# A change to a kernel

A Trainium2 kernel in raw Bass. Each change is traced through the code before it is run; then its result is given, and at the end why.

## The inputs

From the reference program:

~~~python
D_MODEL = 1024
BATCH = 1
SEQ = 512
DEPTH = 2
CHUNK = 64
HEAD_DIM = 64
ATT_HEADS = 6
ATT_WIDTH = ATT_HEADS * HEAD_DIM
ATT_LEFT_CHUNKS = 8
ATT_BAND = (ATT_LEFT_CHUNKS + 1) * CHUNK
REL_CLIP = 128
CONV_WIDTH = D_MODEL // 4
CONV_KERNEL = 31
RET_HEADS = 6
RET_WIDTH = RET_HEADS * HEAD_DIM
D_MIX = ATT_WIDTH + CONV_WIDTH + RET_WIDTH
D_IN = 3 * ATT_WIDTH + 2 * CONV_WIDTH + 4 * RET_WIDTH
SPLITS = (ATT_WIDTH, 2 * ATT_WIDTH, 3 * ATT_WIDTH,
          3 * ATT_WIDTH + 2 * CONV_WIDTH,
          3 * ATT_WIDTH + 2 * CONV_WIDTH + RET_WIDTH,
          3 * ATT_WIDTH + 2 * CONV_WIDTH + 2 * RET_WIDTH,
          3 * ATT_WIDTH + 2 * CONV_WIDTH + 3 * RET_WIDTH)
D_FF = 4 * D_MODEL
ROPE_BASE = 10000.0
EPS = 1e-6
NEG_INF = -1e30
DEPTH_2 = 1
ATTN_PATTERNS = ((128, 1), (512, 4), (2048, 16))
N_PATTERNS = 3
HEADS_PER_PATTERN = 4
N_ATTN_HEADS = N_PATTERNS * HEADS_PER_PATTERN
ATTN_WIDTH = N_ATTN_HEADS * HEAD_DIM
Q_BLOCK = 128
REL_BUCKETS = 32
def setup_inputs(seed=0):
    out = dict(first_inputs(seed))
    for name, value in second_inputs(seed + 1).items():
        if name != "x":
            out[name + "_2"] = value
    return out
def setup_inputs(seed=0):
    import zlib
    import numpy as np
    out = dict(_drawn_inputs(seed))
    spreads = {}
    factors = {'norm_mlp_pre': 3.026,
     'norm_mlp_post': 3.213,
     'conv_ln_g': 3.414,
     'conv_ln_b': 3.704,
     'ffn1_norm_2': 8.0,
     'mix_norm_2': 8.0,
     'ssm_a_re_2': 64.0,
     'ssm_a_im_2': 58.008,
     'ssm_log_dt_2': 64.0,
     'ssm_b_re_2': 64.0,
     'ssm_b_im_2': 64.0,
     'ssm_c_re_2': 64.0,
     'ssm_c_im_2': 64.0,
     'rel_table_2': 2.776,
     'mem_norm_2': 8.0,
     'ffn2_norm_2': 24.754,
     'final_norm_2': 8.006}
    for name, (base, spread) in spreads.items():
        noise = np.random.default_rng([zlib.crc32(name.encode()), seed]).standard_normal(out[name].shape)
        drawn = base * np.exp(spread * noise) if base else spread * noise
        out[name] = __import__('jax').numpy.asarray(drawn.astype(out[name].dtype))
    for name, factor in factors.items():
        out[name] = (out[name] * factor).astype(out[name].dtype)
    return out
~~~

## The kernel

This version passes the check below. Parts that the changes do not touch are left out, as marked.

~~~python
from contextlib import ExitStack
import concourse.bass as bass
import numpy as np
from concourse import mybir
F32 = mybir.dt.float32
F32R = mybir.dt.float32r
I32 = mybir.dt.int32
ALU = mybir.AluOpType
ACT = mybir.ActivationFunctionType
AX_X = mybir.AxisListType.X
P = 128
SEQ = 512
TOKT = SEQ // P
DM = 1024
KD = DM // P
DEPTH = 2
HD = 64
# ... lines 18 to 36 left out
SSM_W = 512
SSM_G = 16
SSM_N = 64
STILES = SSM_W // SSM_G * SSM_N // P
# ... lines 41 to 50 left out
WCOLS = 256
# ... lines 52 to 54 left out
class Piece:
    def __init__(self, rows, cols, w, kt, kind, src="", group=None, narrow=False):
        self.rows, self.cols, self.w, self.kt, self.kind, self.src = rows, cols, w, kt, kind, src
        self.group, self.narrow = group, narrow
def number(*parts):
# ... lines 60 to 68 left out
        b.tiles = b.w // P if b.kind == "feat" else (MEMT if b.src == "w_kv" else TOKT)
# ... lines 70 to 80 left out
    for b in pieces:
        b.t0 = sum(groups[:b.g])
        b.bank = 0 if b.narrow else 2 * (b.g % 2)
        if b.first:
            banks = [b.bank + (m if b.kind == "feat" else m // 2) for m in range(b.tiles)]
            b.need = [last_tile[q] for q in banks]
            for m, q in enumerate(banks):
                last_tile[q] = b.t0 + m + 1
# ... lines 89 to 100 left out
ONCE = Turn()
def layer_pieces():
    out = []
    a = ATT_W
    def feat(c0, c1):
        for c in range(c0, c1, WCOLS):
            out.append(Piece(0, c, min(WCOLS, c1 - c), KD, "feat", "w_in"))
    def tok(c0, c1):
        for c in range(c0, c1, WCOLS):
            out.append(Piece(0, c, min(WCOLS, c1 - c), KD, "tok", "w_in"))
    feat(3 * a, 3 * a + 2 * CONV_W)
    feat(0, 2 * a)
    tok(2 * a, 3 * a)
    r = 3 * a + 2 * CONV_W
    feat(r, r + 2 * RET_W)
    tok(r + 2 * RET_W, r + 3 * RET_W)
    feat(r + 3 * RET_W, r + 4 * RET_W)
    for c in range(0, DM, WCOLS):
        out.append(Piece(0, c, WCOLS, KD, "feat", "w_out"))
    for half in range(2):
        for j in range(8):
            out.append(Piece(0, half * 2048 + j * WCOLS, WCOLS, KD, "feat", "w_up"))
        for j in range(4):
            for kb in range(2):
                out.append(Piece(half * 2048 + kb * KB, j * WCOLS, WCOLS, KD, "feat", "w_down",
# ... lines 126 to 128 left out
def third_pieces():
    out, start = [], {}
    def ffn(name):
        start[name + "_up"] = len(out)
        for j in range(F2 // WCOLS):
            for c in (0, F2):
                out.append(Piece(0, c + j * WCOLS, WCOLS, KD, "feat", name + "_in"))
        start[name + "_down"] = len(out)
        for j in range(DM // WCOLS):
            k0 = 0
            for kt in FFN_PARTS:
                out.append(Piece(k0 * P, j * WCOLS, WCOLS, kt, "feat", name + "_down", group=(name, j)))
# ... lines 141 to 143 left out
    for c in range(0, 512, WCOLS):
        out.append(Piece(0, c, WCOLS, KD, "feat", "w_kv"))
    start["mv"] = len(out)
    for c in range(512, 1024, WCOLS):
        out.append(Piece(0, c, WCOLS, KD, "tok", "w_kv"))
    col = 0
    for name, width, kind in (("u", SSM_W, "feat"), ("q", A2, "feat"), ("k", A2, "feat"), ("v", A2, "tok"),
# ... lines 151 to 157 stand in the diff
        for c in range(0, DM, WCOLS):
            out.append(Piece(0, col + g * DM + c, WCOLS, KD, "feat", "w_in2", narrow=narrow))
    start["glu"] = len(out)
    for c in range(0, DM, WCOLS):
        out.append(Piece(0, DM + c, WCOLS, 4, "feat", "w_glu"))
        out.append(Piece(0, c, WCOLS, 4, "feat", "w_glu"))
    start["attn_up"] = len(out)
    for c in range(0, DM, WCOLS):
        out.append(Piece(0, c, WCOLS, 2, "feat", "w_attn_up"))
    start["xattn_up"] = len(out)
    for c in range(0, DM, WCOLS):
        out.append(Piece(0, c, WCOLS, 4, "feat", "w_xattn_up"))
    start["w_out2"] = len(out)
    for c in range(0, DM, WCOLS):
        out.append(Piece(0, c, WCOLS, KD, "feat", "w_out2"))
    ffn("ffn2")
    return out, start
def build(nc, ins, outs):
    A = ins
    third_part, AT2 = third_pieces()
    plan = number(*(layer_pieces() for _ in range(DEPTH)), third_part)
    n1 = (len(plan) - len(third_part)) // DEPTH
    plan2 = plan[DEPTH * n1:]
    with ExitStack() as ctx:
# ... lines 182 to 190 left out
        h_hi = at("h_hi", [P, KD, SEQ], F32R, 64)
        h_lo = at("h_lo", [P, KD, SEQ], F32R, 80)
# ... lines 193 to 195 left out
        CZ = OZ + 16
        ident = at("ident_sb", [P, P], F32, CZ)
# ... lines 198 to 200 left out
        rs = at("rs", [P, SEQ], F32, CZ + 2)
        pars = [at("par_sb", [P, 128], F32, CZ + 4), at("par_b", [P, 128], F32, CZ + 7)]
        tiny = at("tiny", [P, 64], F32, CZ + 4.5)
        inverse = tiny[:, 32:32 + TOKT]
# ... lines 205 to 208 left out
        av = at("av", [P, TOKT, ATT_W], F32, FZ + 12)
        rv = at("rv", [P, TOKT, RET_W], F32, FZ + 18)
# ... lines 211 to 238 left out
        s_ps = [ctx.enter_context(nc.psum_tensor(f"score{i}", [P, SEQ], F32)) for i in range(2)]
        t_ps = ctx.enter_context(nc.psum_tensor("turned", [P, SEQ], F32))
        o_ps = ctx.enter_context(nc.psum_tensor("mixed", [P, SEQ], F32))
# ... lines 242 to 251 left out
        S = {n: sem(n) for n in names}
# ... lines 253 to 265 left out
        def round_block(act, n, t=ONCE):
# ... lines 267 to 273 left out
            act.activation(w_hi[:, b.slot, 0:size], w_raw[:, b.slot, 0:size], ACT.Copy).then_inc(S["w_rounded"], 1)
# ... lines 275 to 282 left out
        def product(pe, b, hi, lo, t=ONCE, ready=None, k0=None, width=SEQ, tokens=None, between=None, halfway=None, tile_ready=None, each=None):
            tokens = tokens or (lambda m: lambda a: a[:, m * P:(m + 1) * P])
            pe.wait_ge(S["w_rest"], t.n(b.n + 1))
            k0 = b.k0 if k0 is None else k0
            wh, wl = view(w_hi, b), view(w_lo, b)
            for m in range(b.tiles):
                if b.first and b.need[m]:
                    pe.wait_ge(S["g_free"], t.t(b.need[m]))
                for k in range(b.kt):
                    if ready is not None and m == 0:
                        pe.wait_ge(S["h_ready"], ready + k + 1)
                    if tile_ready is not None and m == 0:
                        pe.wait_ge(tile_ready[0], tile_ready[1] + k0 + k + 1)
                    if b.kind == "feat":
                        c = slice(m * P, (m + 1) * P)
                        dst = bank[b.bank + m][:, 0:width]
                        h, r = tile_in(hi, k0 + k), tile_in(lo, k0 + k)
                        trio = ((wh[:, k, c], h), (wh[:, k, c], r), (wl[:, k, c], h))
                    else:
                        pick = tokens(m)
                        dst = bank[b.bank + m // 2][:, (m % 2) * 256:(m % 2) * 256 + b.w]
                        h, r = pick(hi[:, k, :]), pick(lo[:, k, :])
                        trio = ((h, wh[:, k, :]), (h, wl[:, k, :]), (r, wh[:, k, :]))
                    for j, (lhs, rhs) in enumerate(trio):
                        mm = pe.matmul(dst, lhs, rhs, start=b.first and k == 0 and j == 0,
                                       stop=b.last and k == b.kt - 1 and j == 2)
                    if halfway and k == b.kt // 2 - 1:
                        halfway(m)
                    if each and k < b.kt - 1:
                        each(m, k)
                mm.then_inc(S["units"], 1)
                if each:
                    each(m, b.kt - 1)
                if between:
                    between(m)
        def tile_in(a, k):
            return a[k] if isinstance(a, list) else a[:, k, :]
        def partial(pe, b, hi, lo, ks, ready=None):
# ... lines 321 to 323 left out
            for k in ks:
                if ready is not None:
                    pe.wait_ge(S["h_ready"], ready + k + 1)
                for m in range(b.tiles):
# ... lines 328 to 333 left out
                    mm = pe.matmul(dst, wl[:, k, c], hi[:, k, :], start=False, stop=k == b.kt - 1)
                    if k == b.kt - 1:
                        mm.then_inc(S["units"], 1)
# ... lines 337 to 340 left out
        def norm_squares(act, i, src, sq, wait=None, tiles=range(KD)):
            for k in tiles:
                if wait is not None:
                    act.wait_ge(wait[0], wait[1] + k + 1)
                act.activation(sq[:, k, :], src[:, k, :], ACT.Square).then_inc(S["squares"], 1)
        def norm_add(pe, i, sq, k, n=SEQ):
            pe.wait_ge(S["squares"], KD * (i - 1) + k + 1)
            mm = pe.matmul(o_ps[:, 0:n], ones[:], sq[:, k, :], start=k == 0, stop=k == KD - 1)
            if k == KD - 1:
                mm.then_inc(S["norm_sum"], 1)
# ... lines 351 to 365 left out
        def norm_turn(pe, lay):
            pe.wait_ge(S["rs_ready"], 1 + 4 * lay)
            for q in range(TOKT):
                mm = pe.matmul(o_ps[:, q:q + 1], rs[0:1, P * q:P * q + P], ones[0:1, 0:1], start=True, stop=True)
            mm.then_inc(S["norm_turned"], 1)
        def log_and_exp(act):
            act.preload_act_table_set("natural_log_exp_and_others")
        def norm_rooted(act, i, n=SEQ):
            act.wait_ge(S["norm_sum"], i)
            act.activation(rs[:, 0:n], o_ps[:, 0:n], ACT.Ln, scale=1.0 / DM, bias=eps_c[:, 0:1]).then_inc(S["norm_log"], 1)
            act.wait_ge(S["norm_log"], i)
            act.activation(rs[:, 0:n], rs[:, 0:n], ACT.Exp, scale=-0.5).then_inc(S["rs_ready"], 1)
        def norm_turned(dve, lay):
            dve.wait_ge(S["norm_turned"], lay + 1)
            dve.tensor_scalar(inverse, o_ps[:, 0:TOKT], 1.0, None, ALU.mult).then_inc(S["norm_inv"], 1)
        def norm_scale(dve, i, k, src, dst, gain, n=SEQ):
# ... lines 382 to 385 left out
        def split_hi(act, j, src, wait_sem, wait_base, hi=h_hi):
            for k in range(KD):
                act.wait_ge(wait_sem, wait_base + k + 1)
                act.activation(hi[:, k, :], src[:, k, :], ACT.Copy).then_inc(S["norm_hi"], 1)
# ... lines 390 to 397 left out
        def raw_hi(act, k, gain):
            act.activation(h_hi[:, k, :], x_sb[:, k, :], ACT.Copy, scale=gain[:, k:k + 1]).then_inc(S["norm_hi"], 1)
# ... lines 400 to 421 left out
        def opening(pe, pair, i, sq, ready, order=OPENING, turned=None):
            waited = 0
            for at in order:
# ... lines 425 to 429 left out
                else:
# ... lines 431 to 437 left out
                    for m in range(b.tiles):
# ... lines 439 to 444 left out
                        mm = pe.matmul(dst, wl[:, k, c], h_hi[:, k, :], start=False, stop=k == KD - 1)
                        if k == KD - 1:
                            mm.then_inc(S["units"], 1)
# ... lines 448 to 471 left out
            return 2 * b.tiles if b.kind == "feat" else b.tiles
# ... lines 473 to 491 left out
        def begin_sync(sp):
# ... lines 493 to 499 left out
            sp.dma_start(ident[:], A["c_ident"]).then_inc(consts_in, 16)
# ... lines 501 to 506 left out
            for dst, src in ((head_ones, "c_head_ones"), (swap, "c_swap")):
                sp.dma_start(dst[:], A[src]).then_inc(more_consts_in, 16)
# ... lines 509 to 547 left out
        def layer_tensor(pe, lay):
# ... lines 549 to 551 left out
            def layer_norm_mean(j):
                mat, tiles, _ = LN[j]
                for q, m in enumerate(tiles):
                    mm = pe.matmul(t_ps[:], mat[:], out_sb[:, m, :], start=q == 0, stop=q == len(tiles) - 1)
                mm.then_inc(S["ln_mean"], 1)
            def layer_norm_var(j):
                mat, tiles, _ = LN[j]
                pe.wait_ge(S["ln_sq_s"], cnt("ln_sq_s", sum(len(LN[q][1]) for q in range(j + 1))))
                for q, m in enumerate(tiles):
                    mm = pe.matmul(t_ps[:], mat[:], sq_tile(m), start=q == 0, stop=q == len(tiles) - 1)
# ... lines 562 to 574 left out
            def turn(s):
# ... lines 576 to 581 left out
                for j in range(q + 1):
                    mm = pe.transpose(t_ps[:, P * j:P * j + P], probs[:, s % 4, P * j:P * j + P], ident[:])
                mm.then_inc(S["turned_ps"], 1)
            def mix(s):
# ... lines 586 to 590 left out
                for j in range(q + 1):
                    mm = pe.matmul(o_ps[r, P * q:P * q + P], av[:, j, HD * h:HD * h + HD],
# ... lines 593 to 651 left out
            def pair_var(j):
                pe.wait_ge(S["ln_sq_s"], cnt("ln_sq_s", 2 + j))
                for q in range(TOKT):
                    mm = pe.matmul(t_ps[:, 2 * q:2 * q + 2], ret_sq[:, j - 1, P * q:P * q + P],
                                   head_ones[:, 0:P:HD], start=True, stop=True)
                mm.then_inc(S["ln_var"], 1)
            def pair_spread(j):
                pe.wait_ge(S["ret_inv"], cnt("ret_inv", j))
                for q in range(TOKT):
                    for head in range(2):
                        one = pair_inverse[:, 2 * q + head:2 * q + head + 1].broadcast_to([P, HD])
                        mm = pe.matmul(t_ps[HD * head:HD * head + HD, P * q:P * q + P], one, ident[:],
# ... lines 664 to 758 left out
        def layer_scalar(act, lay):
# ... lines 760 to 767 left out
            def evacuate(b, dst):
                for m in range(b.tiles):
                    act.wait_ge(S["units"], b.u0 + (m + 1 if b.kind == "feat" else m // 2 * 2 + 2))
                    if b.kind == "feat":
                        act.activation(dst(m), tile_of(b, m), ACT.Copy).then_inc(S["g_free"], 1)
                    else:
                        act.activation(dst(m), tile_of(b, m), ACT.Copy, scale=inverse[:, m:m + 1]).then_inc(S["g_free"], 1)
# ... lines 775 to 780 left out
            def layer_norm_root(j):
                act.wait_ge(S["ln_var"], cnt("ln_var", j + 1))
                to, src = (pair_inverse, t_ps[:, 0:2 * TOKT]) if j else (conv_rs, t_ps[:])
                act.activation(to, src, ACT.Ln, scale=1.0 / LN[j][2], bias=eps_c[:, 0:1]).then_inc(S["ln_root"], 1)
                act.wait_ge(S["ln_root"], cnt("ln_root", j + 1))
                act.activation(to, to, ACT.Exp, scale=-0.5).then_inc(S["ret_inv" if j else "conv_inv"], 1)
            def evacuate_one(b, m, dst):
                act.wait_ge(S["units"], b.u0 + (m + 1 if b.kind == "feat" else m // 2 * 2 + 2))
                if b.kind == "feat":
                    act.activation(dst, tile_of(b, m), ACT.Copy).then_inc(S["g_free"], 1)
                else:
                    act.activation(dst, tile_of(b, m), ACT.Copy, scale=inverse[:, m:m + 1]).then_inc(S["g_free"], 1)
            def softmax(i):
# ... lines 794 to 799 left out
                if 2 <= i <= N_ATT + 1:
# ... lines 801 to 805 left out
                    act.activation(probs_t[:, p % 2, 0:P * (q + 1)], t_ps[:, 0:P * (q + 1)],
                                   ACT.Copy).then_inc(S["turned"], 1)
                if i >= 3 and (i - 2) % (2 * TOKT) == 0:
                    pair = (i - 2) // (2 * TOKT)
                    act.wait_ge(S["mixed_ps"], cnt("mixed_ps", 2 * TOKT * pair))
                    act.activation(out_sb[:, pair - 1, :], o_ps[:], ACT.Copy).then_inc(S["att_out"], 1)
            round_block(act, plan1[1].n + 2)
            for m in range(2):
                act.wait_ge(S["g_free"], plan1[1].t0 + m + 1)
# ... lines 815 to 853 left out
            def split_mixed(k):
                act.activation(h_hi[:, k, :], out_sb[:, k, :], ACT.Copy).then_inc(S["norm_hi"], 1)
            act.wait_ge(S["act_own"], cnt("act_own", 2))
            act.wait_ge(S["att_out"], cnt("att_out", 3))
            for p in range(PAIRS):
                act.wait_ge(S["ret_mix"], cnt("ret_mix", 2 * TOKT * (p + 1)))
                act.activation(out_sb[:, 5 + p, :], ret_bank[p][:], ACT.Copy).then_inc(S["ret_out"], 1)
# ... lines 861 to 872 left out
            for b in plan1[W_OUT:W_OUT + 4]:
                for m in range(2):
# ... lines 875 to 877 left out
                    act.activation(out_sb[:, k, :], tile_of(b, m), ACT.Copy).then_inc(S["g_free"], 1)
# ... lines 879 to 882 left out
            def squared(b, i, t, half):
                j = b.i - UP[half]
                for m in range(2):
                    act.wait_ge(S["g_free"], t.t(b.t0 + m + 1))
                    act.activation(tt[:, 2 * j + m, :], tt[:, 2 * j + m, :], ACT.Square).then_inc(S["f_sq"], 1)
                for m in range(2):
                    act.wait_ge(S["f_sq"], cnt("f_sq", 16 * half + i * 4 + (2 * j + m + 1)))
                    act.activation(f_hi[:, i * 4 + (2 * j + m), :], tt[:, 2 * j + m, :],
                                   ACT.Copy).then_inc(S["f_hi_s"], 1)
# ... lines 892 to 900 left out
            act.wait_ge(S["g_free"], plan1[DOWN[0]].t0)
            with act.Fori(0, 2) as i:
                t = Turn(i, dn=4, du=8, dt=4)
                for b in plan1[DOWN[0]:DOWN[0] + 4]:
                    if b.last:
                        for m in range(2):
                            act.wait_ge(S["units"], t.u(b.u0 + m + 1))
                            act.activation(out_sb[:, i * 4 + (b.i - DOWN[0]) // 2 * 2 + m, :],
                                           tile_of(b, m), ACT.Copy).then_inc(S["g_free"], 1)
# ... lines 910 to 920 left out
                    norm_squares(act, N0 + 3, out_sb, sq_f, wait=(S["g_free"], last_down), tiles=(k, k + 1))
            norm_squares(act, N0 + 3, out_sb, sq_f, wait=(S["g_free"], last_down), tiles=(KD - 2, KD - 1))
            norm_rooted(act, N0 + 3)
            split_x(act, N0 + 4, sq_f, next_gain, (S["x_done"], cnt("x_done", KD)))
        def layer_vector(dve, lay, step):
# ... lines 926 to 934 left out
            for b, dst in ((plan1[0], ca[:, :, PAD:PAD + SEQ]), (plan1[1], cg)):
                for m in range(2):
                    dve.wait_ge(S["units"], b.u0 + m + 1)
                    dve.tensor_tensor(dst[:, m, :], tile_of(b, m), rs[:], ALU.mult).then_inc(S["g_free"], 1)
# ... lines 939 to 970 left out
            def pair_scale(j):
# ... lines 972 to 974 left out
                dve.tensor_tensor(tile, tile, t_ps[:], ALU.mult).then_inc(S["ret_scaled"], 1)
# ... lines 976 to 1031 left out
            for s, (h, j) in enumerate(rsteps):
                size = SEQ - P * j
                if h == 4 and j == 0:
                    dve.wait_ge(S["ret_mix"], cnt("ret_mix", 2 * TOKT))
# ... lines 1036 to 1069 left out
            def activated(b, i, t, half):
                j = b.i - UP[half]
                dve.wait_ge(S["g_free"], t.t(b.t0))
# ... lines 1073 to 1116 left out
        v2 = at("v2", [P, TOKT, A2], F32, FZ + 48)
# ... lines 1118 to 1123 left out
        bc = at("bc", [P, 4, STILES * SSM_G], F32, FZ + 60)
        bbar = at("bbar", [P, 4, STILES * SSM_G], F32, FZ + 64)
# ... lines 1126 to 1133 left out
        x_kept = nc.dram_tensor("x_kept", [P, KD, SEQ], F32, kind="Internal").ap()
        state = at("state", [P, 2, 2, SEQ], F32, 48)
        z_sin = at("z_sin", [P, 2, 2, SEQ], F32, 56)
        sp_ = at("state_par", [P, 24, STILES], F32, CZ + 5.5)
# ... lines 1138 to 1149 left out
        gates_kept = nc.dram_tensor("gates_kept", [2, P, KD, SEQ], F32, kind="Internal").ap()
# ... lines 1151 to 1153 left out
        keep1 = [rs[:], spare_bc[:]]
        keep2 = [rs[:], spare_x[:, 0, :], spare_x[:, 1, :], spare_end[:]]
        glu_b_t, glu_a_t = [rs[:], spare_end[:]], [spare_x[:, 0, :], spare_x[:, 1, :]]
# ... lines 1157 to 1168 left out
        gate1 = [q2[:, j, :] for j in (1, 3, 5)] + [k2[:, j, :] for j in range(1, 6)]
        gate2_t = at("gate2_t", [P, KD, SEQ], F32, FZ + 60)
        gate2 = [gate2_t[:, j, :] for j in range(KD)]
        mix_sq = at("mix_sq", [P, KD, SEQ], F32, FZ + 60)
        gains2 = {n: par2[:, 8 * i:8 * i + 8] for i, n in enumerate(("ffn1", "mem", "mix", "ffn2", "final"))}
        a_re, a_im, log_dt = (par2[:, 40 + 16 * i:56 + 16 * i] for i in range(3))
# ... lines 1175 to 1181 stand in the diff
                  "g2_hi", "g2_s", "final_s", "stored"]
        S.update({n: sem(n) for n in names2})
        n_up, n_down = F2T, F2T - 2
        first_q = AT2["q"]
# ... lines 1186 to 1199 stand in the diff
        NX = len(xsteps)
        LATER = 2 * PATTERNS * TOKT
        N_ALL = NX + N2
        YS_AT = NX + 8
        spill = [S[f"spill{q}"] for q in range(4)]
# ... lines 1205 to 1207 left out
        for n in range(N_ALL + 3):
            steps_at.setdefault(beats[n * len(beats) // (N_ALL + 3)], []).append(n)
# ... lines 1210 to 1217 left out
        def third_sync(sp):
# ... lines 1219 to 1233 left out
            sp.wait_ge(S["g_free"], plan2[AT2["mk"]].t0)
            sp.dma_start(x_kept, x_sb[:]).then_inc(S["x_kept_s"], 16)
            def keep(b, m):
# ... lines 1237 to 1239 left out
                sp.wait_ge(S["g_free"], b.t0 + m + 1)
# ... lines 1241 to 1243 left out
            for b in plan2[AT2["gate1"]:AT2["gate0"]]:
# ... lines 1245 to 1250 left out
                if b.i == AT2["gate2"]:
                    sp.wait_ge(S["y_s"], 4)
# ... lines 1253 to 1278 left out
        def third_tensor(pe):
            cnt = counts(DEPTH)
            N0 = 1 + 4 * DEPTH
            def ffn(name, g_base, i0, sq, ready):
                up, down = AT2[name + "_up"], AT2[name + "_down"]
                opening(pe, plan2[up:up + 2], i0, sq, ready)
                with pe.Fori(0, 10) as i:
                    for b in plan2[up + 2:up + 4]:
                        product(pe, b, h_hi, h_lo, Turn(i, dn=2, du=4, dt=4))
                for i in range(2):
                    for b in plan2[down:down + 8]:
                        product(pe, b, g_hi, g_lo, Turn(i, dn=8, du=16, dt=4),
# ... lines 1291 to 1293 left out
                            for k in range(KD):
                                norm_add(pe, N0 + 1, mem_t, k, MEM)
            ffn("ffn1", 0, N0, sq_f, cnt("h_ready", 0))
            for b in plan2[AT2["mk"]:AT2["u"]]:
                product(pe, b, m_hi, m_lo, ready=cnt("h_ready", KD) if b.i == AT2["mk"] else None, width=MEM)
                if b.i == AT2["mk"]:
# ... lines 1300 to 1309 stand in the diff
            def scan_in(s):
                pe.wait_ge(S["bt_s"], s + 1)
                if s:
                    pe.wait_ge(S["bu_read"], s)
                for j in range(2):
                    mm = pe.matmul(s_ps[j][:], b_turned[:, s % 2, P * j:P * j + P], u_sb[:, s // 4, :],
                                   start=True, stop=True)
                mm.then_inc(S["bu_ps"], 1)
            def scan_out(s):
                pe.wait_ge(S["real_s"], s + 1)
                pe.wait_ge(S["state_s"], s + 1)
                if s % 4 == 0:
                    pe.wait_ge(S["y_read"], s // 4) if s else pe.wait_ge(S["norm_log"], N0 + 2)
                for j in range(2):
                    mm = pe.matmul(o_ps[:], c_mat[:, s % 4, j, :], state[:, s % 2, j, :],
                                   start=s % 4 == 0 and j == 0, stop=s % 4 == 3 and j == 1)
                mm.then_inc(S["y_ps"], 1)
            turn_b(0)
            pe.wait_ge(S["g_free"], plan2[AT2["q"]].t0)
            for b in plan2[AT2["q"]:AT2["gate2"]]:
                def between(m):
                    s = slot_of(b, m)
                    if s is not None:
                        scan_in(s)
                        if s >= 2:
# ... lines 1335 to 1343 stand in the diff
            def score_free(n):
                if n == 0:
                    pe.wait_ge(S["bu_read"], STILES)
                elif n >= 2 + NX:
                    pe.wait_ge(S["s2_bias"], n - 1 - NX)
                elif n >= 2:
# ... lines 1350 to 1363 left out
            def turn2(n):
# ... lines 1365 to 1371 left out
                else:
                    pe.wait_ge(S["bt_s"], STILES)
                for j in range(size // P):
                    mm = pe.transpose(t_ps[:, P * j:P * j + P], row2[:, n % 3, P * j:P * j + P], ident[:])
                mm.then_inc(S["s2_turn_ps"], 1)
            def mix_x(n):
                h, i = xsteps[n]
                pe.wait_ge(S["s2_turn"], n + 1)
                if i == 0:
                    if h == 0:
                        pe.wait_ge(S["y_read"], 4)
                    elif h == 1:
                        pe.wait_ge(S["g_free"], plan2[AT2["gate2"]].t0)
                    else:
                        pe.wait_ge(S["yx_s"], h - 1)
                for j in range(MEMT):
                    mm = pe.matmul(mix2_bank[h % 2][:, P * i:P * i + P], mv[:, j, P * h:P * h + P],
                                   row2_t[:, n % 2, P * j:P * j + P], start=j == 0, stop=j == MEMT - 1)
                mm.then_inc(S["s2_mix"], 1)
            def mix2(s):
# ... lines 1392 to 1394 left out
                hg = s // TOKT
# ... lines 1396 to 1443 left out
        def third_gpsimd(pool):
            cnt = counts(DEPTH)
            N0 = 1 + 4 * DEPTH
            def silu_by_root(base):
                with pool.Fori(0, 11) as i:
                    for m in range(2):
                        pool.wait_ge(S["silu"], base + i * 2 + (m + 1))
                        pool.tensor_tensor(swi[:, m, :], swi[:, m, :], rs[:], ALU.mult).then_inc(S["silu_r"], 1)
# ... lines 1452 to 1459 left out
            pool.wait_ge(S["bbar_s"], 3)
            def mats(s):
                b = s % 4
                if s >= 4:
                    pool.wait_ge(S["turned_b"], s - 3)
                    pool.wait_ge(S["y_ps"], s - 3)
# ... lines 1466 to 1480 left out
            def sines(s):
                pool.wait_ge(S["scanned"], 2 * s + 2)
                if s >= 2:
                    pool.wait_ge(S["state_s"], s - 1)
# ... lines 1485 to 1504 left out
            pool.wait_ge(S["z_sin_s"], 2 * STILES)
# ... lines 1506 to 1525 left out
        def third_scalar(act):
# ... lines 1527 to 1529 left out
            def evacuate(b, dst, func=ACT.Copy, scale=1.0, width=SEQ, m0=0):
                for m in range(b.tiles):
                    act.wait_ge(S["units"], b.u0 + (m + 1 if b.kind == "feat" else m // 2 * 2 + 2))
                    act.activation(dst(m), tile_of(b, m, width), func, scale=scale).then_inc(S["g_free"], 1)
            def ffn(name, i0):
                up, down = AT2[name + "_up"], AT2[name + "_down"]
                summed = plan2[down].t0
                def gate(b, i, t):
                    for m in range(2):
                        act.wait_ge(S["g_free"], t.t(b.t0 + m + 1))
                        act.activation(swi[:, m, :], swi[:, m, :], ACT.Silu).then_inc(S["silu"], 1)
                def round_gated(b, i, t):
                    for m in range(2):
                        act.wait_ge(S["g_free"], t.t(b.t0 + m + 1))
                        act.activation(g_hi[:, i * 2 + m, :], swi[:, 2 + m, :], ACT.Copy).then_inc(S["g2_hi"], 1)
# ... lines 1545 to 1563 left out
                                norm_squares(act, N0 + 4, x_sb, out_sb, wait=(S["g_free"], summed), tiles=(k, k + 1))
                            if name == "ffn1" and b.i == down + 4 * q + 1 and k >= 0:
                                act.wait_ge(S["h_ready"], cnt("h_ready", 2 * KD))
                                norm_squares(act, N0 + 2, x_sb, x2_sq, wait=(S["g_free"], summed), tiles=(k, k + 1))
# ... lines 1568 to 1577 left out
            norm_squares(act, N0 + 2, x_sb, x2_sq, wait=(S["g_free"], plan2[AT2["ffn1_down"]].t0), tiles=(KD - 2, KD - 1))
            norm_rooted(act, N0 + 2)
            act.wait_ge(S["g_free"], plan2[AT2["mk"]].t0)
            for b in plan2[AT2["mk"]:AT2["u"]]:
                if b.kind == "feat":
# ... lines 1583 to 1589 left out
            act.wait_ge(S["coef_t"], 1)
            act.activation(sp_[:, 2, :], sp_[:, 1, :], ACT.Exp).then_inc(S["coef_a"], 1)
            act.wait_ge(S["coef_t"], 2)
# ... lines 1593 to 1609 left out
            def copy_b(s):
                act.wait_ge(S["turned_b"], s + 1)
                if s >= 2:
                    act.wait_ge(S["bu_ps"], s - 1)
                act.activation(b_turned[:, s % 2, :], t_ps[:, 0:2 * P], ACT.Copy).then_inc(S["bt_s"], 1)
            copy_b(0)
            waves(0)
            due = None
            for b in plan2[AT2["q"]:AT2["gate2"]]:
                for m in range(b.tiles):
# ... lines 1620 to 1625 stand in the diff
                        to, t = (q2, 2 * (b.i - AT2["q"]) + m) if b.i < AT2["k"] else (k2, 2 * (b.i - AT2["k"]) + m)
# ... lines 1627 to 1634 stand in the diff
                        t = 2 * (b.i - AT2["gate1"]) + m
                        dst = keep1[t % 2]
                        if t >= 2:
                            act.wait_ge(spill[t % 2], 16 * (t // 2))
                        else:
                            act.wait_ge(S["bbar_s"], 2)
                    act.activation(dst, src, ACT.Copy).then_inc(S["g_free"], 1)
                    s = slot_of(b, m)
                    if s is not None and s + 1 < STILES:
# ... lines 1644 to 1646 left out
            def copy_turned(n):
# ... lines 1648 to 1651 left out
                act.activation(row2_t[:, n % 2, 0:size], t_ps[:, 0:size], ACT.Copy).then_inc(S["s2_turn"], 1)
            def copy_mixed(hg):
                g = hg % PATTERNS
                act.wait_ge(S["s2_mix"], NX + TOKT * (hg + 1))
# ... lines 1656 to 1658 left out
                for dst, src in ((pv, mix2_bank[hg % 2]), (mb, bank[3])):
                    d, s_ = dst[:, hg // PATTERNS % 2, g, :], src[:]
                    if r > 1:
                        d, s_ = d.rearrange("p (m r) -> p m r", r=r), s_.rearrange("p (r m) -> p m r", r=r)
                    act.activation(d, s_, ACT.Copy).then_inc(S["s2_out"], 1)
# ... lines 1664 to 1668 left out
            def softmax2(n):
# ... lines 1670 to 1676 left out
                elif n < N_ALL:
# ... lines 1678 to 1682 left out
                group, left = divmod(n - 2, TOKT)
                if left == 0 and 1 <= group <= XH:
                    h = group - 1
                    act.wait_ge(S["s2_mix"], TOKT * (h + 1))
                    act.activation(yx[:, h, :], mix2_bank[h % 2][:], ACT.Copy).then_inc(S["yx_s"], 1)
# ... lines 1688 to 1692 left out
                if YS_AT <= n < YS_AT + 4:
                    act.wait_ge(S["s2_mix"], NX)
                    act.activation(ys_hi[:, n - YS_AT, :], u_sb[:, n - YS_AT, :],
                                   ACT.Copy).then_inc(S["ys_hi_s"], 1)
            for b in plan2[AT2["gate2"]:AT2["glu"]]:
                for m in range(2):
# ... lines 1699 to 1703 left out
                    if b.i < AT2["gate0"]:
                        if t == 0:
                            act.wait_ge(spill[0], spill_base[0])
                        if t == 1:
                            act.wait_ge(S["state_s"], STILES)
# ... lines 1709 to 1714 left out
                    act.activation(dst, tile_of(b, m), ACT.Copy).then_inc(S["g_free"], 1)
                round_block(act, b.n + 2)
                if b.i == AT2["gate2"]:
                    for a in range(4):
                        act.wait_ge(S["y_s"], a + 1)
                        act.activation(u_sb[:, a, :], u_sb[:, a, :], ACT.Gelu_apprx_tanh).then_inc(S["gelu_s"], 1)
                    log_and_exp(act)
                    act.wait_ge(S["gelu_s"], 4)
            for q in range(4):
                act.wait_ge(spill[q], spill_base[q] + 32)
            for b in plan2[AT2["glu"]:AT2["attn_up"]]:
# ... lines 1726 to 1732 left out
                    act.activation(dst, tile_of(b, m), func).then_inc(S["g_free"], 1)
                round_block(act, b.n + 2)
                if p == 0 and j == 1:
                    weights_of(SLOTS - 1)
                    act.wait_ge(S["g_free"], plan2[AT2["glu"] + 1].t0)
                    for tile in glu_b_t + total:
                        act.activation(tile, tile, ACT.Sigmoid).then_inc(S["sig"], 1)
                if p == 1 and j == 1:
                    act.wait_ge(S["s2_mix"], N_ALL)
                    act.wait_ge(S["yx_s"], XH)
                    for k in range(4):
                        act.activation(yx_hi[:, k, :], yx[:, k, :], ACT.Copy).then_inc(S["y_hi_s"], 1)
# ... lines 1745 to 1748 left out
                if p == 3 and j == 1:
                    act.wait_ge(S["ya_s"], SLOTS)
                    for k in range(2):
                        act.activation(ya_hi[:, k, :], ya[:, k, :], ACT.Copy).then_inc(S["y_hi_s"], 1)
# ... lines 1753 to 1759 left out
            for b in plan2[AT2["xattn_up"]:AT2["w_out2"]]:
                round_block(act, b.n + 2)
                for m in range(2):
                    t = 2 * (b.i - AT2["xattn_up"]) + m
                    act.wait_ge(S["merged"], t + 1)
                    act.activation(mg_hi[:, t, :], total[t], ACT.Copy).then_inc(S["mg_hi_s"], 1)
# ... lines 1766 to 1770 left out
            norm_squares(act, N0 + 4, x_sb, out_sb, wait=(S["g_free"], plan2[AT2["ffn2_down"]].t0), tiles=(KD - 2, KD - 1))
            norm_rooted(act, N0 + 4)
        def third_vector(dve, step):
# ... lines 1774 to 1776 left out
            def ffn(name, g_base, i0):
                up, down = AT2[name + "_up"], AT2[name + "_down"]
                def by_root(b, i, t):
                    dve.wait_ge(S["g_free"], t.t(b.t0))
                    for m in range(2):
                        dve.wait_ge(S["units"], t.u(b.u0 + m + 1))
                        dve.tensor_tensor(swi[:, m, :], tile_of(b, m), rs[:], ALU.mult).then_inc(S["g_free"], 1)
# ... lines 1784 to 1787 left out
                        dve.tensor_tensor(swi[:, 2 + m, :], tile_of(b, m), swi[:, m, :], ALU.mult).then_inc(S["g_free"], 1)
# ... lines 1789 to 1830 left out
            dve.tensor_tensor(row(1), a_re, row(0), ALU.mult).then_inc(S["coef_t"], 1)
# ... lines 1832 to 1836 left out
            dve.tensor_scalar(row(4), row(3), BELOW_PI, -BELOW_PI, ALU.min, ALU.max).then_inc(S["coef_t"], 1)
# ... lines 1838 to 1859 left out
            wide = lambda i: sp_[:, i, :].unsqueeze(2).broadcast_to([P, STILES, SSM_G])
            b_re, b_im = by_state(bc[:, 0, :]), by_state(bc[:, 1, :])
            for out_i, x1, x2, op in ((0, b_re, b_im, ALU.subtract), (1, b_im, b_re, ALU.add)):
                step(dve.tensor_tensor(by_state(bbar[:, out_i, :]), wide(16), x1, ALU.mult))
                step(dve.tensor_tensor(by_state(bbar[:, 2, :]), wide(18), x2, ALU.mult))
                dve.tensor_tensor(bbar[:, out_i, :], bbar[:, out_i, :], bbar[:, 2, :], op).then_inc(S["bbar_s"], 1)
                dve.wait_ge(S["bbar_s"], out_i + 1)
            dve.tensor_scalar(bbar[:, 3, :], bc[:, 3, :], -1.0, None, ALU.mult).then_inc(S["bbar_s"], 1)
            for b in plan2[AT2["u"]:AT2["q"]]:
                rest_block(dve, b.n + 2)
            def phase_step(s, part):
                if s == STILES:
# ... lines 1872 to 1880 left out
                elif part == 1:
# ... lines 1882 to 1885 left out
                    dve.wait_ge(S["fract_low"], s + 1)
                    dve.tensor_scalar(to, to, 0.5, -0.5, ALU.min, ALU.max).then_inc(S["phased"], 1)
            def state_sum(s):
                for w, op, signal in ((0, ALU.subtract, "real_s"), (1, ALU.add, "state_s")):
                    dve.wait_ge(S["z_sin_s"], 2 * s + w + 1)
                    dve.wait_ge(S["z_cos_s"], 2 * s + w + 1)
# ... lines 1892 to 1899 stand in the diff
                    dve.wait_ge(S["z_sin_s"], 2 * s - 2)
                    dve.wait_ge(S["z_cos_s"], 2 * s - 2)
                if s:
                    dve.wait_ge(S["summed"], 2 * s)
                cos, sin = trig[:, s % 2, 0, :], trig[:, s % 2, 1, :]
                br, bi = s_ps[0][:], s_ps[1][:]
                z = [z_sc[:, s % 2, w, :] for w in range(2)]
                dve.tensor_tensor(z[0], br, cos, ALU.mult).then_inc(S["rotated"], 1)
                dve.tensor_tensor(z[1], bi, cos, ALU.mult).then_inc(S["rotated"], 1)
                dve.tensor_tensor(tmp2[:, 0, :], bi, sin, ALU.mult).then_inc(S["rotated"], 1)
# ... lines 1910 to 1915 stand in the diff
                dve.tensor_tensor(z[0], z[0], tmp2[:, 0, :], ALU.add).then_inc(S["summed"], 1)
                dve.tensor_tensor(z[1], z[1], tmp2[:, 1, :], ALU.subtract).then_inc(S["summed"], 1)
                phase_step(s + 1, 1)
                decay = sp_[:, 2, s:s + 1].broadcast_to([P, SEQ])
                for w in range(2):
                    dve.wait_ge(S["summed"], 2 * s + w + 1)
# ... lines 1922 to 1924 left out
                if rest is not None:
# ... lines 1926 to 1928 left out
                if s >= 2:
                    dve.wait_ge(S["y_ps"], s - 1)
# ... lines 1931 to 1933 left out
            def skip(a):
                dve.wait_ge(S["y_ps"], 4 * a + 4)
                dve.scalar_tensor_tensor(out=u_sb[:, a, :], in0=u_sb[:, a, :], scalar=ssm_d[:, a:a + 1], in1=o_ps[:],
                                         op0=ALU.mult, op1=ALU.add).then_inc(S["y_read"], 1)
                dve.wait_ge(S["y_read"], a + 1)
                dve.sem_inc(S["y_s"], 1)
# ... lines 1940 to 1942 left out
            for b in plan2[AT2["q"]:AT2["gate2"]]:
                for m in range(b.tiles):
                    s, last_tile = slot_of(b, m), m == b.tiles - 1
                    if s is not None:
                        scan(s, rest=b.n + 2 if last_tile else None)
                    elif last_tile:
                        rest_block(dve, b.n + 2)
            state_sum(STILES - 1)
            skip(3)
# ... lines 1952 to 2009 left out
            for b in plan2[AT2["glu"]:AT2["attn_up"]]:
                p, j = divmod(b.i - AT2["glu"], 2)
                rest_block(dve, b.n + 2)
                if j:
                    dve.wait_ge(S["sig"], 2 * p + 4)
                    for part_, other in ((0, glu_b_t), (1, glu_a_t)):
                        dve.wait_ge(S["g_free"], b.t0 + 2 * part_)
# ... lines 2017 to 2033 left out
            def gated(b, m, gate, t):
                dve.wait_ge(S["g_free"], b.t0 + m)
                dve.wait_ge(S["units"], b.u0 + m + 1)
                dve.tensor_tensor(gate[t], gate[t], tile_of(b, m), ALU.mult).then_inc(S["g_free"], 1)
                dve.wait_ge(S["g_free"], b.t0 + m + 1)
# ... lines 2039 to 2065 left out
                    dve.tensor_tensor(x_sb[:, k, :], x_sb[:, k, :], tile_of(b, m), ALU.add).then_inc(S["g_free"], 1)
# ... lines 2067 to 2070 left out
            for k in range(KD):
                dve.scalar_tensor_tensor(out=out_sb[:, k, :], in0=x_sb[:, k, :], scalar=gains2["final"][:, k:k + 1],
                                         in1=rs[:], op0=ALU.mult, op1=ALU.mult).then_inc(S["final_s"], 1)
# ... lines 2074 to 2176 left out
    plan2, _ = third_pieces()
# ... lines 2178 to 2204 left out
~~~

## The check

Each version is built for the chip and then run in the instruction-level simulator with its race detector on. The run must end, and the outputs must be finite and agree with the reference within bounds. A version can fail by a data race, a semaphore race, a deadlock, NaN or inf, wrong values, a read of memory that it has not written, or a refusal by the build. The simulator fills memory that was never written with NaN and refuses most reads of bytes that still belong to an earlier tile. The race detector takes semaphore waits and drains, with what follows from them, as order. Queue order serves between TensorE's matmuls and transposes, except in the row-tile case below; on another engine it does not order a compute instruction's write after an earlier compute instruction's read, whatever the distance. It also counts as data races, when nothing orders them, two engines on one PSUM bank and 32-partition quadrant, reads included; two matmuls from different row tiles of one tiling mode into one bank and quadrant; and two Pool instructions in which different Q7 cores both read or both write the same 16 partitions, the cores being counted from each operand's start partition. A wait on an engine's compute instruction covers its earlier compute instructions. Most reads of SBUF or PSUM bytes last written under another tensor's name are refused, padding included.

## Change 1, to the kernel above

~~~diff
--- before.py
+++ after.py
@@ -151,7 +151,7 @@
                               ("xq", 512, "feat")):
         start[name] = len(out)
         for c in range(col, col + width, WCOLS):
-            out.append(Piece(0, c, WCOLS, KD, kind, "w_in2"))
+            out.append(Piece(0, c, WCOLS, KD, "feat" if name == "v" and c > col else kind, "w_in2"))
         col += width
     for g, narrow in ((1, False), (2, True), (0, True)):
         start[f"gate{g}"] = len(out)
@@ -1175,7 +1175,7 @@
         ssm_d = par2[:, 88:92]
         names2 = ["mem_in", "bc_in", "time_in", "mat_zero", "mats", "turns_a", "turns_s", "fract", "fract_low", "phased",
                   "trig_s", "rotated", "summed", "scanned", "z_sin_s", "z_cos_s", "real_s", "x_kept_s", "x_back", "coef_a",
-                  "coef_t", "bbar_s", "turned_b", "bt_s", "bu_ps", "bu_read", "state_s", "y_ps", "y_read", "y_s", "gelu_s",
+                  "coef_t", "bbar_s", "turned_b", "bt_s", "values_turned", "values_kept", "bu_ps", "bu_read", "state_s", "y_ps", "y_read", "y_s", "gelu_s",
                   "t5_in", "s2_ps", "s2_bias", "s2_max", "s2_exp", "s2_prob", "s2_turn_ps", "s2_turn", "s2_mix", "s2_out",
                   "low_s", "weigh", "lowest", "pool_own", "pv_sum", "ya_s", "yx_s", "ys_hi_s", "y_hi_s", "rest2", "merged", "mg_hi_s", "mg_s",
                   "spill0", "spill1", "spill2", "spill3", "gates_in", "sig", "glu_mul",
@@ -1186,14 +1186,14 @@
         n_proj = AT2["gate2"] - first_q
         slot_at = {}
         for s in range(STILES):
-            slot_at[divmod(s * 2 * n_proj // STILES, 2)] = s
+            slot_at[divmod((s * 2 * n_proj + STILES // 2) // STILES, 2)] = s
         def slot_of(b, m):
             half, left = divmod(m + 1, b.tiles // 2)
             return slot_at.get((b.i - first_q, half - 1)) if left == 0 else None
-        def residues(g, i):
-            if g == 0:
-                return lambda a: a[:, i * P:(i + 1) * P]
-            return lambda a: a.rearrange("p (m r) -> p r m", r=4)[:, i, :]
+        flat_values = rs
+        def values_before(b, m):
+            n = 2 * (b.i - AT2["v"] - 1) + m - 1
+            return n if b.i > AT2["v"] and 0 <= n < 4 else None
         steps2 = [(h, g, i) for h in range(SLOTS) for g in range(PATTERNS) for i in range(TOKT)]
         N2 = len(steps2)
         xsteps = [(h, i) for h in range(XH) for i in range(TOKT)]
@@ -1300,10 +1300,24 @@
                     added_total(pe, N0 + 2, x2_sq)
             for b in plan2[AT2["u"]:AT2["q"]]:
                 product(pe, b, h_hi, h_lo, ready=cnt("h_ready", 2 * KD) if b.i == AT2["u"] else None)
+            turned_b, values = [0], [0]
+            def turn_values(n):
+                b = plan2[AT2["v"] + 1 + n // 2]
+                pe.wait_ge(S["g_free"], b.t0 + n % 2 + 1)
+                pe.wait_ge(S["bt_s"], turned_b[0])
+                if n:
+                    pe.wait_ge(S["values_kept"], n)
+                for i in range(TOKT):
+                    mm = pe.transpose(t_ps[:, P * i:P * i + P], flat_values[:, P * i:P * i + P], ident[:])
+                mm.then_inc(S["values_turned"], 1)
+                values[0] = n + 1
             def turn_b(s):
                 pe.wait_ge(S["mats"], 8 * (s + 1))
                 if s:
                     pe.wait_ge(S["bt_s"], s)
+                if values[0]:
+                    pe.wait_ge(S["values_kept"], values[0])
+                turned_b[0] = s + 1
                 for j in range(2):
                     mm = pe.transpose(t_ps[:, P * j:P * j + P], b_mat[:, s % 4, j, :], ident[:])
                 mm.then_inc(S["turned_b"], 1)
@@ -1335,9 +1349,11 @@
                             scan_out(s - 2)
                         if s + 1 < STILES:
                             turn_b(s + 1)
-                g = b.i - AT2["v"]
-                product(pe, b, h_hi, h_lo, tokens=(lambda m: residues(g, m)) if b.kind == "tok" else None,
-                        between=between)
+                def halfway(m):
+                    n = values_before(b, m)
+                    if n is not None:
+                        turn_values(n)
+                product(pe, b, h_hi, h_lo, between=between, halfway=halfway)
             def scan_tail(m, k):
                 if k == KD - 1:
                     scan_out(STILES - 2 + m)
@@ -1620,6 +1636,12 @@
                     if due is not None and (m + 1) % (b.tiles // 2) == 0:
                         waves(due)
                         due = None
+                    n = values_before(b, m)
+                    if n is not None:
+                        c = 256 + P * n
+                        act.wait_ge(S["values_turned"], n + 1)
+                        act.activation(v2[:, :, c:c + P], t_ps[:].rearrange("p (i f) -> p i f", i=TOKT),
+                                       ACT.Copy).then_inc(S["values_kept"], 1)
                     act.wait_ge(S["units"], b.u0 + (m + 1 if b.kind == "feat" else m // 2 * 2 + 2))
                     src = tile_of(b, m)
                     if b.i < AT2["v"]:
@@ -1627,8 +1649,11 @@
                         r = (1, 4, 4)[t // 2]
                         dst = to[:, t, :].rearrange("p (r m) -> p m r", r=r) if r > 1 else to[:, t, :]
                         src = src.rearrange("p (m r) -> p m r", r=r) if r > 1 else src
+                    elif b.i == AT2["v"]:
+                        dst = v2[:, m, 0:256]
                     elif b.i < AT2["xq"]:
-                        dst = v2[:, m, 256 * (b.i - AT2["v"]):256 * (b.i - AT2["v"]) + 256]
+                        dst = flat_values[:].rearrange("p (r m) -> p m r", r=4)
+                        src = src.rearrange("p (m r) -> p m r", r=4)
                     elif b.i < AT2["gate1"]:
                         dst = xq[:, 2 * (b.i - AT2["xq"]) + m, :]
                     else:
@@ -1892,8 +1917,6 @@
                     dve.tensor_tensor(state[:, s % 2, w, :], state[:, s % 2, w, :], z_sin[:, s % 2, w, :],
                                       op).then_inc(S[signal], 1)
             def scan(s, rest=None):
-                if s >= 6 and s % 4 == 2:
-                    skip(s // 4 - 1)
                 dve.wait_ge(S["trig_s"], 3 * s + 3)
                 dve.wait_ge(S["bu_ps"], s + 1)
                 if s >= 2:
@@ -1910,6 +1933,8 @@
                 dve.tensor_tensor(tmp2[:, 1, :], br, sin, ALU.mult).then_inc(S["bu_read"], 1)
                 if s:
                     state_sum(s - 1)
+                if s >= 5 and s % 4 == 1:
+                    skip(s // 4 - 1)
                 phase_step(s + 1, 0)
                 dve.wait_ge(S["rotated"], 3 * s + 3)
                 dve.wait_ge(S["bu_read"], s + 1)
~~~

### Trace

Step 1. The hunks in order.
- `third_pieces`: the second and later `v` pieces become "feat", so tiles per piece, `t0`, `u0` and banks change.
- `names2`: two new semaphores, `values_turned` and `values_kept`.
- `slot_at` is shifted by half a step. `residues` goes, `flat_values = rs` and `values_before` come.
- PE: `turn_values` writes `t_ps` from `rs`. `turn_b` gains a wait.
- PE: `halfway` calls `turn_values`, and `tokens` is dropped.
- ACT: a copy from `t_ps` to `v2` before some evacuations.
- ACT: the first `v` piece goes to `v2[:, m, 0:256]`, the others to `rs`.
- DVE: `skip` moves from the start of scan 6, 10, 14 to the middle of scan 5, 9, 13.

Step 2. Piece numbering. With width 768, q, k and v have 3 pieces each, xq has 2 and gate1 has 4, so `n_proj` = 15. Relative index 6 is the tok `v` piece with 4 tiles; 7 and 8 are feat with 2 each. `b.tiles`, `b.need` and `t0` all come from `kind` in `number`, and `product` increments `units` once per tile for either kind. The readers use `b.t0` and `b.u0`, so no printed constant goes stale. The bank parity by `b.g` is unaffected because the piece count is unchanged.

Step 3. Slots. STILES = 16, so `(30*s + 8)//16` gives 0, 2, 4, 6, 8, 9, 11, 13, 15, 17, 19, 21, 23, 24, 26, 28. All are distinct and below 30. As (piece, half): s4 (4,0), s5 (4,1), s6 (5,1), s7 (6,1), s8 (7,1), s9 (8,1), s10 (9,1), s15 (14,0). For the tok piece, `slot_of` answers at m=3 for half 1, so s7 is reached. For feat, half-1 = m. No slot is lost, and PE, ACT and DVE use the same function.

Step 4. `values_before`: (7,0) gives -1, so None; (7,1) gives 0; (8,0) gives 1; (8,1) gives 2; (9,0) gives 3; (9,1) gives 4, so None. `turn_values(n)` waits for tile n%2 of piece 7+n//2. So n=0 is tile (7,0), n=1 is (7,1), n=2 is (8,0), n=3 is (8,1). Each turn falls one tile after the tile it needs.

Step 5. Are the values in the old layout? Old, for groups 1 and 2: `residues` selected tokens 4m+i, so `v2[m, i, c]` held token 4m+i. New: `dst` as "p (r m) -> p m r" and `src` as "p (m r) -> p m r" put token 4m+r of feature f at `rs[f, 128r+m]`. Block i transposed gives `t_ps[m, 128i+f]` = token 4m+i, feature f. The copy puts it at `v2[m, i, 256+128n+f]`. Columns 256 to 767 are filled by n = 0..3, 128 each. The first piece uses the default `tokens`, `a[:, m*P:(m+1)*P]`, as `residues(0, m)` did. The old evacuation had no scale either. The values agree.

Step 6. Operand legality. The transposes take 128x128 F32 from `rs` and `ident`, into one F32 bank, 4 x 512 bytes = 2 KiB. ScalarE may read PSUM and write SBUF, in three dimensions here. `rs` is declared `[P, SEQ]` F32 and written under its own name by the evacuation before each read. PE writes into `t_ps` in the middle of another bank's accumulation. By the Trainium skill's PSUM page, clearing of `has_written` is per bank and quadrant, so the open group is not touched.

Step 7. Is `rs` free at (7,0)? It last held the mix norm's root, made by `norm_rooted(act, N0 + 2)` and consumed in making `h_hi`/`h_lo`. The `u` product waits `ready=cnt("h_ready", 2 * KD)` plus each k+1. ACT's evacuation of (7,0) waits on `units` from PE, which came after all of those. The body of `norm_scale` is left out, but its result goes into what `h_ready` counts. The ffn1 readers in DVE and Pool lie earlier in that chain. The next owner is `keep1[0]` at gate1 t=0, whose write comes on ACT after its wait `values_turned >= 4`. That closes the last PE read.

Step 8. Reuse of `rs` between tiles. The ACT write for (7,1) follows `act.wait_ge(S["values_turned"], 1)`; the write for (8,0) follows a wait for 2, for (8,1) a wait for 3. PE reads after `g_free >= b.t0 + n % 2 + 1`. Read after write and write after read are both waited, and the chain orders write after write too.

Step 9. `t_ps` exclusivity. Users here: `turn_b`, `copy_b`, `turn_values` and the new copy. `turn_values` waits `bt_s >= turned_b[0]`, the latest `turn_b`, and `values_kept >= n`. `turn_b` waits `bt_s >= s` and `values_kept >= values[0]`. At (7,1), `turned_b[0]` is 9, since s7 turned 8. After the phase `turn2` waits `bt_s >= STILES`, and copy_b(15) stands later on ACT than the fourth value copy. No PE write can meet an ACT read.

Step 10. Could the new waits lock? Around (7,1):
- PE ends piece 6 with scan_in(7), scan_out(5), turn_b(8). Lines 1644 to 1646 are left out; `turn_b`/`copy_b` pairing shows that they must hold copy_b(8) and set `due`.
- ACT at (7,0) does waves(8), needing DVE's phase_step(8) in scan(7), which needs only scan_in(7), waves(7) and earlier work. It then evacuates to `rs`.
- PE at (7,1), k=3, has `g_free` and `bt_s` 9, and turns.
- ACT at (7,1) sees `values_turned` 1, copies, then waits for `units`; PE finishes the tile with nothing more from ACT.
- PE then does scan_in(8), scan_out(6), turn_b(9) with `values_kept` 1, already on its way.
- ACT evacuates and does copy_b(9).

At (8,0) ACT first runs waves(9), then waits for 2; PE's turn 1 needs `g_free` of (7,1) and `bt_s` 10, both earlier on ACT. At (8,1) turn 2 needs the evacuation of (8,0), which is ahead. At (9,0) turn 3 needs (8,1) and `bt_s` 11, from copy_b(10) after (8,1). Every edge points backwards.

Step 11. The moved `skip`. Scan 5: skip(0) waits `y_ps >= 4`, that is scan_out(3), issued by PE at s5 after scan_in(5). Its needs are `state_s` 4, from state_sum(3) inside scan(4). No need comes from the rest of scan(5). Scan 9: skip(1) waits for scan_out(7), issued at s9, needing state_sum(7) from scan(8). Scan 13: skip(2) likewise waits for scan_out(11). scan_out(4), at s6, waits `y_read` 1, given in scan 5. The tail's skip(3) is unchanged. `u_sb[:, a]` is overwritten only after `y_ps`, and scan_in of steps 4a..4a+3 comes earlier on PE, so the write is ordered.

Step 12. Did the old `skip` provide a drain at scan 6, 10, 14 that others lean on? Its wait on `y_read` ran only in one scan of four; the other scans do the same buffer rotation through `summed`, `z_sin_s` and `z_cos_s` waits. Nothing printed depends on it.

Step 13. Consecutive slots s4 (4,0) and s5 (4,1): waves(5) at ACT (4,1) needs phase_step(5) in scan(4), which needs scan_in(4) at PE (4,0). Adjacent slots of this kind run through. s12 (11,1) and s13 (12,0) are similar, inside gate1; the spill waits there are fed by sync from `g_free` of earlier tiles.

Step 14. `v2` readers. `mix2`'s head is left out, but turn_b(11) on PE waits `values_kept >= 4`, which covers all four copies before any later PE read. The first 256 columns are earlier on ACT.

Step 15. Weighing. No fault was found. What remains unseen is any further use of `residues`, the semaphore total and the host packing. The riskiest new access is the write of `rs` at (7,1) over bytes that PE transposes; `act.wait_ge(S["values_turned"], n + 1)` closes it. The version is expected to pass.

Verdict before the run: it passes the check (chance of passing: 86 in 100).

### Result

The version passed the check. It also gave the right result on a Trainium2 chip.

## Why change 1 passed

A near version deadlocked:

~~~text
DeadlockException: Deadlock detected!
simulate(): machine quiescent with 16 timeline(s) still parked — deadlock:
  core 0 I-11106: parked on SemWait { wait: SyncWait { sync_type: semaphore, id: 195, ant_name: Some("y_ps"), wait_mode: sem_ge_imm, wait_value: Some(6), wait_reg: None }, receive_overhead_ns: 35 }
  core 0 I-13170: parked on SemWait { wait: SyncWait { sync_type: semaphore, id: 112, ant_name: Some("units"), wait_mode: sem_ge_imm, wait_value: Some(318), wait_reg: None }, receive_overhead_ns: 8 }
[cut]
~~~

From that version to this one:

~~~diff
--- before.py
+++ after.py
@@ -1194,5 +1194,5 @@
         def values_before(b, m):
             n = 2 * (b.i - AT2["v"] - 1) + m - 1
-            return n if 0 <= n < 4 else None
+            return n if b.i > AT2["v"] and 0 <= n < 4 else None
         steps2 = [(h, g, i) for h in range(SLOTS) for g in range(PATTERNS) for i in range(TOKT)]
         N2 = len(steps2)
~~~

The place most easily broken is the tile at which `turn_values` is called. In `values_before`, n is `2 * (b.i - AT2["v"] - 1) + m - 1`. The first `v` piece is still "tok" with four tiles, so at m=3 n is -2 + 3 - 1 = 0. Without `b.i > AT2["v"]` the formula accepts that tile.

PE would then call `turn_values(0)` halfway through the fourth tile of the first `v` piece and wait `g_free >= b.t0 + 1` of the next piece. That tile's matmuls stand later on the same PE queue, so PE waits for its own later work. ACT would not even reach its `values_turned` wait at that tile: its evacuation of m=2 waits `units` for b.u0 + 4, which counts the fourth tile that PE has not finished. With the guard, n=0 falls only on the second tile of the next piece, after the tile it turns.

The near version's `y_ps >= 6` fits: the sixth increment is `scan_out(5)`, issued by the `between` at slot 7, which is that same m=3, after `halfway`. The waiter is likely Pool's `mats(9)` (`s - 3`); the message does not name it. The wait for `units` 318 is likely ACT's at m=2 of that piece, though its base `b.u0` cannot be fully recounted from printed lines. The rule comes from the code: an engine runs its waits in queue order, so none may need its own later increment. The chip run of the passing version was right; no chip run of the near version is shown.

The trace in hindsight. Steps 4 and 10 decided it: each turn falls one tile after its source, and every wait points at earlier work. Step 4 began its list at (7,0), however, and never evaluated (6,3), where the formula gives 0 and only `b.i > AT2["v"]` rejects it; so the riskiest line went unnamed, and step 15 picked the `rs` rewrite instead.

Step 10 rests on left-out lines for `due` and `copy_b`, step 7 on the left-out body of `norm_scale`, step 14 on the head of `mix2`. The pass settles these for the simulator, with the unseen uses of `residues`, the semaphore total and the host packing of step 15; the chip run gave the right result.

To carry over. When a call site is chosen by an index formula over pieces with different tile counts, evaluate it at every tile of the neighbouring pieces too, and check that the wait it triggers needs nothing issued later on the same engine.
